# Rebalancing of the output projection's opening weight splits, earlier operand combinations for its products, and an earlier low-part step in the band-attention units

A Trainium2 kernel in raw Bass, reviewed for correctness before it was run.

## The reference

~~~python
import jax, jax.numpy as jnp
from jax import lax
import numpy as np
D_MODEL = 2048
BATCH = 1
SEQ = 1024
DEPTH = 1
CHUNK = 64
EPS = 1e-6
NEG_INF = -1e30
A_HEADS = 6
A_DK = 128
A_DV = 128
A_QF = A_HEADS * A_DK
A_WIDTH = A_HEADS * A_DV
B_HEADS = 5
B_DH = 128
B_WIDTH = B_HEADS * B_DH
B_PREV_CHUNKS = 8
B_BAND = B_PREV_CHUNKS + 1
REL_CLIP = 128
C_HEADS = 5
C_DK = 64
C_DV = 128
C_QK = C_HEADS * C_DK
C_WIDTH = C_HEADS * C_DV
ROPE_BASE = 10000.0
D_MIX = A_WIDTH + B_WIDTH + C_WIDTH
SPLIT_SIZES = (A_QF, A_QF, A_WIDTH, A_WIDTH,
               B_WIDTH, B_WIDTH, B_WIDTH, B_WIDTH,
               C_QK, C_QK, C_WIDTH, C_WIDTH)
D_IN = 2 * A_QF + 2 * A_WIDTH + 4 * B_WIDTH + 2 * C_QK + 2 * C_WIDTH
kernel_name = "hybrid_hgrn2_bandattn_retention"
def rmsnorm(x, gain):
    x32 = x.astype(jnp.float32)
    y = x32 * lax.rsqrt(jnp.mean(x32 * x32, axis=-1, keepdims=True) + EPS)
    return (y * gain.astype(jnp.float32)).astype(x.dtype)
def split_columns(t):
    parts, start = [], 0
    for size in SPLIT_SIZES:
        parts.append(t[..., start:start + size])
        start += size
    return parts
def hgrn2_group(q, f_logit, i, lb, gain):
    f32 = jnp.float32
    bsz, s, _ = q.shape
    n = s // CHUNK
    lb = lb.astype(f32)
    z = f_logit.astype(f32)
    log_f = jnp.logaddexp(jnp.log(lb), jnp.log1p(-lb) + jax.nn.log_sigmoid(z))
    k = (1.0 - lb) * jax.nn.sigmoid(-z)
    q = jax.nn.silu(q.astype(f32)) * (A_DK ** -0.5)
    def to_chunks(t, d):
        return t.reshape(bsz, n, CHUNK, A_HEADS, d).transpose(1, 0, 3, 2, 4)
    qc, kc, gc = to_chunks(q, A_DK), to_chunks(k, A_DK), to_chunks(log_f, A_DK)
    vc = to_chunks(i.astype(f32), A_DV)
    causal = jnp.tril(jnp.ones((CHUNK, CHUNK), dtype=bool))
    def step(state, inp):
        qn, kn, vn, gn = inp
        b = jnp.cumsum(gn, axis=2)
        b_last = b[:, :, -1:, :]
        o_inter = jnp.einsum('bhtk,bhkv->bhtv', qn * jnp.exp(b), state)
        diff = b[:, :, :, None, :] - b[:, :, None, :, :]
        decay = jnp.exp(jnp.where(causal[:, :, None], diff, -jnp.inf))
        scores = jnp.einsum('bhtsk,bhsk->bhts', qn[:, :, :, None, :] * decay, kn)
        o = o_inter + jnp.einsum('bhts,bhsv->bhtv', scores, vn)
        new_state = (jnp.exp(b_last[:, :, 0, :])[..., None] * state
                     + jnp.einsum('bhsk,bhsv->bhkv', kn * jnp.exp(b_last - b), vn))
        return new_state, o
    s0 = jnp.zeros((bsz, A_HEADS, A_DK, A_DV), f32)
    _, o = lax.scan(step, s0, (qc, kc, vc, gc))
    o = o * lax.rsqrt(jnp.mean(o * o, axis=-1, keepdims=True) + EPS) * gain.astype(f32)
    return o.transpose(1, 0, 3, 2, 4).reshape(bsz, s, A_WIDTH)
def band_attention_group(q, k, v, rel_bias):
    f32 = jnp.float32
    bsz, s, _ = q.shape
    n = s // CHUNK
    def to_chunks(t):
        return t.reshape(bsz, n, CHUNK, B_HEADS, B_DH).transpose(0, 3, 1, 2, 4)
    qc, kc, vc = to_chunks(q), to_chunks(k), to_chunks(v)
    pad = ((0, 0), (0, 0), (B_PREV_CHUNKS, 0), (0, 0), (0, 0))
    band_idx = jnp.arange(n)[:, None] + jnp.arange(B_BAND)[None, :]
    k_band = jnp.pad(kc, pad)[:, :, band_idx].reshape(bsz, B_HEADS, n, B_BAND * CHUNK, B_DH)
    v_band = jnp.pad(vc, pad)[:, :, band_idx].reshape(bsz, B_HEADS, n, B_BAND * CHUNK, B_DH)
    q_pos = jnp.arange(CHUNK)
    k_pos = jnp.arange(B_BAND * CHUNK) - B_PREV_CHUNKS * CHUNK
    rel = q_pos[:, None] - k_pos[None, :]
    bias = rel_bias[:, jnp.clip(rel, -REL_CLIP, REL_CLIP) + REL_CLIP].astype(f32)
    valid = (jnp.arange(n)[:, None] + jnp.arange(B_BAND * CHUNK)[None, :] // CHUNK) >= B_PREV_CHUNKS
    scores = jnp.einsum('bhnqd,bhnkd->bhnqk', qc, k_band, preferred_element_type=f32)
    scores = scores * (B_DH ** -0.5) + bias[None, :, None]
    scores = jnp.where(valid[None, None, :, None, :], scores, NEG_INF)
    p = jax.nn.softmax(scores, axis=-1)
    o = jnp.einsum('bhnqk,bhnkd->bhnqd', p.astype(v_band.dtype), v_band, preferred_element_type=f32)
    return o.transpose(0, 2, 3, 1, 4).reshape(bsz, s, B_WIDTH)
def apply_rotary(t, cos, sin):
    t1, t2 = t[..., :C_DK // 2], t[..., C_DK // 2:]
    c, s = cos[None, :, None, :], sin[None, :, None, :]
    return jnp.concatenate([t1 * c - t2 * s, t1 * s + t2 * c], axis=-1)
def retention_group(q, k, v, cos, sin):
    f32 = jnp.float32
    bsz, s, _ = q.shape
    n = s // CHUNK
    q = apply_rotary(q.astype(f32).reshape(bsz, s, C_HEADS, C_DK), cos, sin)
    k = apply_rotary(k.astype(f32).reshape(bsz, s, C_HEADS, C_DK), cos, sin) * (C_DK ** -0.5)
    def to_chunks(t, d):
        return t.reshape(bsz, n, CHUNK, C_HEADS, d).transpose(0, 3, 1, 2, 4)
    qc, kc = to_chunks(q, C_DK), to_chunks(k, C_DK)
    vc = to_chunks(v.astype(f32).reshape(bsz, s, C_HEADS, C_DV), C_DV)
    log_gamma = jnp.log1p(-jnp.exp2(-5.0 - jnp.arange(C_HEADS, dtype=f32)))
    pos = jnp.arange(CHUNK, dtype=f32)
    rel = pos[:, None] - pos[None, :]
    decay_mask = jnp.where(rel >= 0, jnp.exp(log_gamma[:, None, None] * jnp.maximum(rel, 0.0)), 0.0)
    scores = jnp.einsum('bhnik,bhnjk->bhnij', qc, kc) * decay_mask[None, :, None]
    o_intra = jnp.einsum('bhnij,bhnjv->bhniv', scores, vc)
    k_dec = kc * jnp.exp(log_gamma[:, None] * (CHUNK - 1 - pos)[None, :])[None, :, None, :, None]
    d_state = jnp.einsum('bhnjk,bhnjv->bhnkv', k_dec, vc)
    chunk_decay = jnp.exp(log_gamma * CHUNK)[None, :, None, None]
    def step(state, ds):
        return chunk_decay * state + ds, state
    s0 = jnp.zeros((bsz, C_HEADS, C_DK, C_DV), f32)
    _, prev_state = lax.scan(step, s0, d_state.transpose(2, 0, 1, 3, 4))
    prev_state = prev_state.transpose(1, 2, 0, 3, 4)
    q_dec = qc * jnp.exp(log_gamma[:, None] * (pos + 1.0)[None, :])[None, :, None, :, None]
    o = o_intra + jnp.einsum('bhnik,bhnkv->bhniv', q_dec, prev_state)
    o = o * lax.rsqrt(jnp.mean(o * o, axis=-1, keepdims=True) + EPS)
    return o.transpose(0, 2, 3, 1, 4).reshape(bsz, s, C_WIDTH)
def hybrid_layer(x, w_in, norm_gain, lb, hgrn_gain, rel_bias, w_out, cos, sin):
    h = rmsnorm(x, norm_gain)
    proj = jnp.einsum('bsd,de->bse', h, w_in)
    aq, af, ai, ag, bq, bk, bv, bg, cq, ck, cv, cg = split_columns(proj)
    ya = hgrn2_group(aq, af, ai, lb, hgrn_gain).astype(x.dtype) * jax.nn.silu(ag)
    yb = band_attention_group(bq, bk, bv, rel_bias).astype(x.dtype) * jax.nn.silu(bg)
    yc = retention_group(cq, ck, cv, cos, sin).astype(x.dtype) * jax.nn.silu(cg)
    y = jnp.concatenate([ya, yb, yc], axis=-1)
    return x + jnp.einsum('bse,ed->bsd', y, w_out)
def setup_inputs(seed: int = 0) -> dict:
    key = jax.random.key(seed)
    ks = jax.random.split(key, 8)
    x = jax.random.normal(ks[0], (BATCH, SEQ, D_MODEL), jnp.float32)
    w_in = jax.random.normal(ks[1], (DEPTH, D_MODEL, D_IN), jnp.float32) * D_MODEL ** -0.5
    norm_gain = 1.0 + 0.05 * jax.random.normal(ks[2], (DEPTH, D_MODEL), jnp.float32)
    lb_logits = 0.5 * jax.random.normal(ks[3], (DEPTH, A_QF), jnp.float32)
    hgrn_norm_gain = 1.0 + 0.05 * jax.random.normal(ks[4], (DEPTH, A_DV), jnp.float32)
    rel_bias = 0.1 * jax.random.normal(ks[5], (DEPTH, B_HEADS, 2 * REL_CLIP + 1), jnp.float32)
    w_out = jax.random.normal(ks[6], (DEPTH, D_MIX, D_MODEL), jnp.float32) * D_MIX ** -0.5
    final_gain = 1.0 + 0.05 * jax.random.normal(ks[7], (D_MODEL,), jnp.float32)
    return {"x": x, "w_in": w_in, "norm_gain": norm_gain, "lb_logits": lb_logits,
            "hgrn_norm_gain": hgrn_norm_gain, "rel_bias": rel_bias, "w_out": w_out,
            "final_gain": final_gain}
def reference(x, w_in, norm_gain, lb_logits, hgrn_norm_gain, rel_bias, w_out, final_gain):
    s = x.shape[1]
    lb_all = jnp.cumsum(jax.nn.softmax(lb_logits.astype(jnp.float32), axis=0), axis=0)
    lb_all = lb_all - lb_all[0:1]
    inv_freq = ROPE_BASE ** (-jnp.linspace(0.0, 1.0, C_DK // 2, dtype=jnp.float32))
    ang = jnp.arange(s, dtype=jnp.float32)[:, None] * inv_freq[None, :]
    cos, sin = jnp.cos(ang), jnp.sin(ang)
    for layer in range(DEPTH):
        x = hybrid_layer(x, w_in[layer], norm_gain[layer], lb_all[layer], hgrn_norm_gain[layer],
                         rel_bias[layer], w_out[layer], cos, sin)
    return rmsnorm(x, final_gain)
_drawn_inputs = setup_inputs
def setup_inputs(seed=0):
    import zlib
    import numpy as np
    out = dict(_drawn_inputs(seed))
    spreads = {}
    factors = {'hgrn_norm_gain': 3.414, 'rel_bias': 29.628}
    for name, (base, spread) in spreads.items():
        noise = np.random.default_rng([zlib.crc32(name.encode()), seed]).standard_normal(out[name].shape)
        drawn = base * np.exp(spread * noise) if base else spread * noise
        out[name] = __import__('jax').numpy.asarray(drawn.astype(out[name].dtype))
    for name, factor in factors.items():
        out[name] = (out[name] * factor).astype(out[name].dtype)
    return out
~~~

## The kernel before

This version passed the check below.

Parts that the change does not touch are left out, as marked.

~~~python
from contextlib import ExitStack
import numpy as np
import concourse.bass as bass
from concourse import mybir
F32 = mybir.dt.float32
F32R = mybir.dt.float32r
I8 = mybir.dt.int8
ALU = mybir.AluOpType
ACT = mybir.ActivationFunctionType
AX_X = mybir.AxisListType.X
P = 128
D_MODEL, SEQ = 2048, 1024
KB = D_MODEL // P
GRAN = 4
NG = KB // GRAN
BLK = SEQ // P
HALF = 512
EPS = 1e-6
NEG_INF = -1e30
SAFE = 40.0
A_HEADS, A_DK = 6, 128
B_HEADS, B_DH, B_BAND = 5, 128, 5
C_HEADS, C_DK = 5, 64
REL = 2 * 128 + 1
BAND = B_BAND * P
B0, C0 = A_HEADS, A_HEADS + B_HEADS
UNITS = A_HEADS + B_HEADS + C_HEADS
TB = 4 * A_HEADS
TC = TB + 4 * B_HEADS
TO = TC + 3 * C_HEADS
IN_PAIRS = 15
IN_TILES = 2 * IN_PAIRS
IN_STEPS = 7 * IN_PAIRS
IN_GRANULES = 2 * IN_STEPS
IN_RAWS = 6
STD = TO - IN_TILES
DIRECT = TO - 3
W0 = IN_GRANULES + NG * STD
A_FROM, A_EACH, B_FROM, B_EACH = -4, 20, 121, 12
A_LATE = 2
C_AT = [183, 192, 201, 210]
PAIRS, HK = D_MODEL // P // 2, KB // 2
# ... lines 43 to 45 left out
PRODUCTS = [
# ... lines 47 to 55 left out
IN_PRODUCTS = [M2, M5, M1, M6, M7, M3, M4]
STEPS = PAIRS * len(PRODUCTS)
OPEN = 4
GRANULES = 2 * STEPS
RAWS = 8
YSLOTS = 4
LEVELS = [64, 32, 16, 8, 4, 2, 1]
NL = len(LEVELS)
NM = NL - 1
WIDE = 2
ROWS = 32
A_M0, A_M1 = 6, 7
A_PARTS = 3
# ... lines 69 to 72 left out
PARTS_C = A_HEADS * A_PARTS
M0_O = M0_C + C_HEADS * C_M0
def shape_tables():
# ... lines 76 to 86 left out
    cos = np.tile(np.cos(ang).astype(np.float32).T, (4, 1))
    sin = np.tile(np.sin(ang).astype(np.float32).T, (4, 1))
# ... lines 89 to 98 left out
def build(nc, xT, wi, w, wo, gain, lbl, hgain, relb, fgain, ident_d, level_d, start_d, rot_d, dec_d, outT):
    y_dram = nc.dram_tensor("y_scratch", (UNITS, P, SEQ), F32, kind="Internal").ap()
    z_dram = nc.dram_tensor("z_scratch", (TO, P, SEQ), F32, kind="Internal").ap()
    rel_dram = nc.dram_tensor("rel_scratch", (B_HEADS, BAND + P), F32, kind="Internal").ap()
    with ExitStack() as ctx:
        def sb(name, shape, dt=F32):
            return ctx.enter_context(nc.sbuf_tensor(name, shape, dt))
        def sem(name):
            return ctx.enter_context(nc.semaphore(name))
# ... lines 108 to 121 left out
        w_lo = [sb(f"w_lo{q}", [P, GRAN, P], F32R) for q in range(NG)]
        w_sum = [over(f"w_sum{q}", [P, GRAN, P], w_at + q * row // 2) for q in range(NG)]
        arena_at = next_at()
        arena = sb("arena", [P, 16, SEQ])
        in_hi = [over(f"in_hi{t}", [P, HK, HALF], arena_at + 8 * t * row, F32R) for t in range(2)]
        in_lo = [over(f"in_lo{t}", [P, HK, HALF], arena_at + (8 * t + 4) * row, F32R) for t in range(2)]
        x_first = over("x_first", [P, HK, HALF], arena_at + 8 * row)
        sq_first = over("sq_first", [P, HK, HALF], arena_at + 12 * row)
        rstd_at = next_at()
        rstd = sb("rstd", [P, SEQ])
        ident = sb("ident", [P, P])
        ones = sb("ones", [P, P], F32R)
        part_at = next_at()
        part_hi = sb("part_hi", [P, HALF], F32R)
        part_lo = sb("part_lo", [P, HALF], F32R)
        stage = sb("stage", [P, SEQ])
        x_even = over("x_even", [P, SEQ], part_at)
        x_entry = [x_even, stage]
        in_raws = [over(f"in_raw{m}", [P, HALF], (at + 15 * row, at + 31 * row, rstd_at)[m // 2] + m % 2 * row // 2)
                   for m in range(IN_RAWS)]
        level = sb("level", [P, NL - WIDE, P], I8)
        gain_sb = sb("gain_sb", [P, KB])
        fgain_sb = sb("fgain_sb", [P, KB])
        hgain_sb = sb("hgain_sb", [P, 1])
        lb_all = sb("lb_all", [P, 4, A_HEADS])
        lb_now = sb("lb_now", [P, 4, 1])
        end_dec = sb("end_dec", [P, BLK])
        row_max = sb("row_max", [P, 2, 1])
        row_sum = sb("row_sum", [P, 2, 1])
        row_inv = sb("row_inv", [P, 2, 1])
        wait_pad = sb("wait_pad", [P, 1])
        land_pad = sb("land_pad", [P, 8])
        eps_sb = sb("eps_sb", [P, 1])
        arena_r = over("arena_r", [P, 16, SEQ], arena_at, F32R)
        def arr(n):
            return arena[:, n, :]
        ones_f32 = stage[:, 0:P]
        def blocks(n):
            return arena[:, n, :].rearrange("p (c t) -> p c t", c=BLK)
        T2, GATE, VT, V, Y, ST, KDT, QE = range(8)
        K, LV1, LV0, B, T3, T1, Q, SC = range(8, 16)
        BQ, BK, BP0, BP1, BT0, BT1, BIAS = Q, K, B, LV0, LV1, SC, ST
        BQH, BKH = T3, KDT
        CQK, CK, CQD, CSC, CST, CKT, CCOS, CSIN, CDEC = Q, K, B, LV0, LV1, SC, ST, KDT, QE
# ... lines 166 to 169 left out
        LV = [LV0, LV1]
        bias = arena[:, BIAS, 0:BAND]
        BP, BT = [BP0, BP1], [BT0, BT1]
        dec = arena[:, CDEC, 0:2 * P + 2]
        scan_mask = sb("scan_mask", [P, HALF], I8)
        def half(n):
            return slice(n * HALF, n * HALF + HALF)
        def score_at(p):
            return P if p + 1 >= B_BAND else 0
        def in_raw_buf(m):
            return in_raws[m % IN_RAWS][:, :].rearrange("p (k t) -> p k t", k=GRAN)
        def wslot(n):
            return n % NG
        U_ROWS = [p // 2 + KB * (p % 2) for p in range(IN_PAIRS - 1)] + [7]
        V_ROWS = [23, 8, 24, 9, 25, 10, 26, 11, 27, 12, 28, 13, 29, 14, 30]
# ... lines 185 to 193 left out
        ACC = [CQK, CK, CKT, CDEC, CQD, CSC, CST, V, T3, VT, CCOS, CSIN, T1, T2, GATE, Y]
        def acc(p, c):
            return arena[:, ACC[2 * p + c[0]], half(c[1])]
        prj = [ctx.enter_context(nc.psum_tensor(f"prj{n}", [P, SEQ], F32)) for n in range(2)]
        mix = [ctx.enter_context(nc.psum_tensor(f"mix{n}", [P, SEQ], F32)) for n in range(2)]
# ... lines 199 to 336 left out
        IN_COMBS = HK * (len(IN_PRODUCTS) - 1)
# ... lines 338 to 345 left out
        SQUARED = [0, 2, 3]
# ... lines 347 to 349 left out
        H_ROWS = list(range(KB - 3)) + [KB - 1, KB - 3, KB - 2]
# ... lines 351 to 357 left out
        IN_ONE = NG // 2 * IN_PAIRS * 5
# ... lines 359 to 377 left out
        def std_used(g):
            return IN_GRANULES + NG * (g - IN_TILES + 1)
        def two_terms(n):
            return len(PRODUCTS[n // 2 // PAIRS][0]) == 2
        first_sum = min(n for n in range(2 * OPEN, GRANULES) if two_terms(n))
        def y_terms(idx):
            return PRODUCTS[idx // HK + 1][2]
        def y_count(idx):
            return 16 * sum(len(y_terms(e)) for e in range(idx % YSLOTS, idx + 1, YSLOTS))
        Y_COMBS = HK * (len(PRODUCTS) - 1)
        def combs_at(v):
            if OPEN <= v < PAIRS:
                return [2 * (v - OPEN), 2 * (v - OPEN) + 1]
            return [v] if PAIRS <= v < Y_COMBS else []
        def squares_at(v):
            j, p = divmod(v, PAIRS)
            if j == 4:
                return [(p, C21)]
            if j == 5:
                return [(p, C12)] + ([(p - 1, C22)] if p > 0 else [])
            if j == 6:
                return [(PAIRS - 1, C22) if p == 0 else (p - 1, C11)]
            return [(PAIRS - 1, C11)] if v == STEPS else []
        squares = [(v, p, c) for v in range(STEPS + 1) for p, c in squares_at(v)]
        last_square = [max(q for q, sq in enumerate(squares) if sq[2][1] == n) for n in range(2)]
        first_square = [min(q for q, sq in enumerate(squares) if sq[2][1] == n) for n in range(2)]
        def step_used(s):
            return W0 + (OPEN + s + 1 if s < OPEN else 2 * s + 2)
        block = ctx.enter_context(nc.Block())
        XS = [T1, T2, T3, GATE]
        SQ = [VT, V]
        YS = [T3, CCOS, CSIN, VT]
        @block.sync
        def _(sp):
# ... lines 412 to 435 left out
            def load_x(k):
                if k == HK - 1:
                    sp.wait_ge(z_even[HK - 1], 32)
                if k == KB - 1:
                    sp.wait_ge(w_split, IN_GRANULES)
                sp.wait_ge(x_row_sem(k), x_row_free(k))
                sp.dma_start(x_row(k), xT[k]).then_inc(x_row_sem(k), 16)
# ... lines 443 to 446 left out
            def load_std_w(n):
                g, q = divmod(n - IN_GRANULES, NG)
                sp.wait_ge(w_used, n + 1 - NG)
                sp.dma_start(w_sum[wslot(n)][:], w[g, :, q]).then_inc(w_in[wslot(n)], 16)
            def store_tile(g):
                sp.wait_ge(tile_evicted, g - IN_TILES + 1)
# ... lines 453 to 520 left out
            def load_open_w(n):
                sp.wait_ge(w_used, W0 + n + 1 - NG)
                sp.dma_start(w_sum[wslot(W0 + n)][:], wo[n % OPEN, PRODUCTS[0][0][0], n // OPEN]
                             ).then_inc(w_in[wslot(W0 + n)], 16)
            def load_raw(n):
                j, p = divmod(n // 2, PAIRS)
                for m, ab in zip(raw_of[n], PRODUCTS[j][0]):
                    if m >= RAWS:
                        sp.wait_ge(w_split, W0 + raw_granule[m - RAWS] + 1)
                    sp.dma_start(raw_buf(m), wo[p, ab, n % 2]).then_inc(raw_in[m % RAWS], 16)
            def load_comb(idx):
# ... lines 532 to 557 left out
            load_residual(2, 1, x2_in)
            load_raw(2 * OPEN + 4)
            load_raw(2 * OPEN + 5)
            load_residual(3, 1, x2_in)
            load_raw(2 * OPEN + 6)
            load_raw(2 * OPEN + 7)
            load_comb(2)
            load_comb(3)
            sp.wait_ge(comb_lo, HK)
            sp.wait_ge(y_stored, 16 * (UNITS + 1))
            for p in range(OPEN, PAIRS):
                load_residual(p, 1, x2_in)
            more_combs = {8: (4, 5), 9: (6, 7)}
            more_combs.update({s: (s - 2,) for s in range(10, Y_COMBS + 2)})
            for s in range(PAIRS, STEPS):
                load_raw(2 * s)
                load_raw(2 * s + 1)
                for idx in more_combs.get(s, ()):
                    load_comb(idx)
                if s < 2 * PAIRS:
                    load_residual(s - PAIRS, 0, x1_in)
            for c in range(2 * KB):
                n, t = 1 - c // KB, c % KB
                sp.wait_ge(out_ready, c + 1)
                sp.dma_start(outT[t][:, half(n)], acc(t // 2, (t % 2, n))).then_inc(out_stored, 16)
            sp.wait_ge(out_stored, 2 * 16 * KB)
            sp.wait_ge(y_stored, 16 * (UNITS + 1))
        @block.gpsimd
        def _(pool):
            nc.gpsimd.memset(ones_f32, 1.0).then_inc(ones_ready, 1)
            nc.gpsimd.memset(eps_sb[:], EPS).then_inc(ones_ready, 1)
            pool.wait_ge(ones_ready, 2)
            nc.gpsimd.tensor_tensor(ones[:], ones_f32, ones_f32, ALU.mult).then_inc(ones_ready, 1)
            pool.wait_ge(ones_ready, 3)
            for n in in_sums:
                a, b = in_raw_of[n]
                for m in (a, b):
                    pool.wait_ge(raw_in[m % IN_RAWS], in_raw_count(m))
                if n >= NG:
                    pool.wait_ge(w_used, n + 1 - NG)
                sign = IN_PRODUCTS[in_step(n)[0] // IN_PAIRS][1]
                nc.gpsimd.tensor_tensor(w_sum[wslot(n)][:], in_raw_buf(a), in_raw_buf(b),
                                        ALU.add if sign > 0 else ALU.subtract).then_inc(in_wsum, 1)
            pool.wait_ge(w_split, IN_ONE)
            for n in range(IN_ONE, IN_GRANULES):
                m = in_raw_of[n][0]
                pool.wait_ge(in_w_hi, n + 1)
                nc.gpsimd.tensor_tensor(w_lo[wslot(n)][:], in_raw_buf(m), w_hi[wslot(n)][:].bitcast(F32),
                                        ALU.subtract).then_inc(w_split, 1)
            for n in range(IN_GRANULES, W0 + 2 * OPEN):
                q, done = wslot(n), n - IN_GRANULES
                pool.wait_ge(w_in[q], 16 * (done // NG + 1))
                nc.gpsimd.tensor_scalar(w_hi[q][:], w_sum[q][:], 1.0, None, ALU.mult).then_inc(w_hi_done, 1)
                pool.wait_ge(w_hi_done, done + 1)
                nc.gpsimd.tensor_tensor(w_lo[q][:], w_sum[q][:], w_hi[q][:].bitcast(F32),
                                        ALU.subtract).then_inc(w_split, 1)
            for n in range(first_sum, GRANULES):
                a, b = raw_of[n]
                for m in (a, b):
                    pool.wait_ge(raw_in[m % RAWS], raw_count(m))
                sign = PRODUCTS[n // 2 // PAIRS][1]
                nc.gpsimd.tensor_tensor(raw_buf(a), raw_buf(a), raw_buf(b), ALU.add if sign > 0 else ALU.subtract
                                        ).then_inc(wsum_done, 1)
        @block.tensor
        def _(pe):
            def nothing():
                pass
            def in_product(n, rows):
# ... lines 626 to 629 left out
                for i in rows:
                    pe.wait_ge(in_comb_lo, HK * j + (i + 1 if j == 0 else HK))
                    for wt, mv in ((w_hi, in_hi), (w_hi, in_lo), (w_lo, in_hi)):
                        last = nc.tensor.matmul(
                            out, wt[wslot(n)][:, i % GRAN, :], mv[j % 2][:, i, :],
                            start=(i == 0 and wt is w_hi and mv is in_hi),
                            stop=(i == HK - 1 and wt is w_lo))
                last.then_inc(w_used, 1)
# ... lines 638 to 898 left out
            def granule(n, s, q):
                pe.wait_ge(w_split, W0 + n + 1)
                product(n, s, range(GRAN * q, GRAN * q + GRAN)).then_inc(w_used, 1)
            for p in range(OPEN):
# ... lines 903 to 906 left out
            for p in range(OPEN):
                pe.wait_ge(w_split, W0 + OPEN + p + 1)
                product(OPEN + p, p, range(GRAN, HK - 1))
            for p in range(OPEN):
# ... lines 911 to 923 left out
        def _(act):
# ... lines 925 to 948 left out
            def copy_v(fills):
                act.wait_ge(filled[0], fills)
                nc.scalar.activation(arr(V), mix[0][:], ACT.Copy).then_inc(drained[0], 1)
            def part_high(src):
                nc.scalar.activation(part_hi[:], src, ACT.Copy).then_inc(parts_hi, 1)
            def load_bias(i):
                act.dma_start(bias, bass.AP(tensor=rel_dram.tensor, offset=i * (BAND + P),
# ... lines 956 to 964 left out
            def in_w_high(n):
# ... lines 966 to 972 left out
                if n >= NG:
                    act.wait_ge(w_used, n + 1 - NG)
                nc.scalar.activation(w_hi[wslot(n)][:], src, ACT.Copy).then_inc(in_w_hi, 1)
            def gain_of(idx, n):
                k = HK * in_terms(idx)[n][0] + idx % HK
# ... lines 978 to 1026 left out
            def evict_until(slot):
                while pe_slot["next"] < DIRECT and 2 * NG * (pe_slot["next"] - IN_TILES + 1) <= slot:
# ... lines 1029 to 1031 left out
                    if g > IN_TILES:
                        act.wait_ge(z_stored, 16 * (g - IN_TILES))
                    nc.scalar.activation(stage[:], prj[std_pair(g)][:], ACT.Copy).then_inc(tile_evicted, 1)
            def a_z_first(u):
                act.wait_ge(z_clamped, u + 1)
# ... lines 1037 to 1105 left out
            h_high(12)
            act.wait_ge(w_used, IN_GRANULES)
            load_z(2, VT, z2_in)
            qe_exp_of(0)
            h_high(13)
            def a_unit(u):
# ... lines 1112 to 1149 left out
                act.wait_ge(filled[1], A_M1 * u + 5)
                nc.scalar.activation(arr(KDT), mix[1][:], ACT.Copy).then_inc(drained[1], 1)
                copy_v(A_M0 * u + 5)
                evict_until(b + 17)
# ... lines 1154 to 1171 left out
            def b_high(i):
                for n, (src, dst) in enumerate(((BQ, BQH), (BK, BKH))):
                    act.wait_ge(bq_ready, 2 * i + n + 1)
                    nc.scalar.activation(arena_r[:, dst, :], arr(src), ACT.Copy).then_inc(bq_high, 1)
            for u in range(A_HEADS):
                a_unit(u)
# ... lines 1178 to 1184 left out
            def b_unit(i):
# ... lines 1186 to 1194 left out
                for n in range(BLK + 2):
# ... lines 1196 to 1211 left out
                    if 1 <= n <= BLK:
                        width = min(n, B_BAND) * P
                        act.wait_ge(filled[1], M1_B + B_M1 * i + 2 * n - 1)
                        nc.scalar.activation(arr(BT[(n - 1) % 2])[:, 0:width], mix[1][:, 0:width],
                                             ACT.Copy).then_inc(drained[1], 1)
                    if n == 5:
                        sigmoid_exp(2 * A_HEADS + i)
# ... lines 1219 to 1228 left out
            def partner(i):
                act.wait_ge(cq_ready, i + 1)
                for t1 in (0, C_DK):
# ... lines 1232 to 1234 left out
                    nc.scalar.activation(arena[t2:end, T3, :], arena[t1:t2, CQK, :],
                                         ACT.Copy).then_inc(c_partner, 1)
            def scaled_k(i):
                act.wait_ge(c_rot, i + 1)
# ... lines 1239 to 1241 left out
            def c_unit(i):
# ... lines 1243 to 1256 left out
                evict_until(b + 2)
                if not late:
                    load_z(TC + 3 * i + 4, VT, z2_in)
                else:
                    sigmoid(m)
                norm_first(1, M1_C + C_M1 * i + 3, m + 1, A_HEADS + i)
                if not late:
                    scaled_k(i + 1)
                    if i < C_HEADS - 3:
                        act.wait_ge(silu_done, m + 1)
                        load_z(TC + 3 * i + 5, T1, z1_in)
                norm_second(A_HEADS + i + 1)
                norm_ln(0, M0_C + C_M0 * i + 3, 16 * (C0 + i) + 16)
                norm_exp(0, M0_C + C_M0 * i + 3)
                evict_until(b + 6)
                if late:
                    store_y(UNITS - 2)
                    partner(i + 1)
                    scaled_k(i + 1)
            def load_y(i):
                if i >= 4:
                    act.wait_ge(comb_lo, i - 3)
                act.dma_start(arr(YS[i % 4])[:, half(0)], y_dram[i][:, half(1)]).then_inc(yl_in[i % 4], 16)
                if i + HK < UNITS - 1:
                    act.dma_start(arr(YS[i % 4])[:, half(1)], y_dram[i + HK][:, half(1)]
                                  ).then_inc(yl_in[i % 4], 16)
            def first_hi(i):
                act.wait_ge(comb_sum, i + 1)
                act.wait_ge(w_used, W0 - NG + 1)
                nc.scalar.activation(slot(mv_hi, 0, i), arr(YS[i % 4])[:, half(0)], ACT.Copy
                                     ).then_inc(comb_hi, 1)
            partner(0)
            act.wait_ge(filled[1], M1_C)
            for zeroed in (CK, CST):
                nc.scalar.activation(arena[C_DK:P, zeroed, :].rearrange("p (c t) -> p c t", c=BLK),
                                     ident[C_DK:P, None, :].to_broadcast([P - C_DK, BLK, P]), ACT.Copy,
                                     scale=0.0).then_inc(c_zeroed, 1)
            scaled_k(0)
# ... lines 1295 to 1300 left out
            copy_v(M0_C + C_M0 * i + 1)
            load_y(3)
            for n in range(4):
                first_hi(n)
            for n in range(4, HK):
                load_y(n)
            norm_first(1, M1_C + C_M1 * i + 3, m, A_HEADS + i)
            norm_second(A_HEADS + i + 1)
            sigmoid(m, GATE)
            for n in range(4, HK - 1):
                first_hi(n)
            norm_ln(0, M0_C + C_M0 * i + 3, 16 * UNITS)
            norm_exp(0, M0_C + C_M0 * i + 3)
            store_y(UNITS - 1)
            first_hi(HK - 1)
            def comb_high(idx):
                act.wait_ge(comb_sum, HK + idx + 1)
                if len(y_terms(idx)) == 2:
                    src = mix[0][:, half(idx % 2)]
                else:
                    src = y_buf(idx, 0)
                act.wait_ge(w_used, step_used(PAIRS * (idx // HK) - 1) if idx >= HK else W0 - NG + 2)
                nc.scalar.activation(slot(mv_hi, idx // HK + 1, idx % HK), src, ACT.Copy).then_inc(comb_hi, 1)
            def w_high(n):
                if two_terms(n):
                    act.wait_ge(wsum_done, n - first_sum + 1)
                else:
                    act.wait_ge(raw_in[raw_of[n][0] % RAWS], raw_count(raw_of[n][0]))
                act.wait_ge(w_used, W0 + n + 1 - NG)
                nc.scalar.activation(w_hi[wslot(W0 + n)][:], raw_buf(raw_of[n][0]), ACT.Copy).then_inc(wo_hi, 1)
            def square(q):
                v, p, c = squares[q]
# ... lines 1333 to 1335 left out
                nc.scalar.activation(rstd[:, half(q % 2)], acc(p, c), ACT.Square).then_inc(fsq_ready, 1)
            def final_rms(n, done):
                act.wait_ge(fss_ready, done + 1)
                inv_rms(mix[0][:, half(n)], mix[0][:, half(n)], D_MODEL,
                        (fin_log, 1, done + 1)).then_inc(fin_rstd, 1)
            for v in range(STEPS):
                for idx in combs_at(v):
# ... lines 1343 to 1354 left out
        def _(dve):
# ... lines 1356 to 1368 left out
            def silu_clamp(m, at=T2):
                ts(arr(at), arr(T1), -SAFE, None, ALU.max).then_inc(silu_clamped, 1)
            def silu_landed(t, m):
                landed(t, T1, z1_in, m + 1).then_inc(z_scaled, 1)
# ... lines 1373 to 1397 left out
            def in_w_low(n):
                dve.wait_ge(in_w_hi, n + 1)
                src = w_sum[wslot(n)][:] if in_two(n) else in_raw_buf(in_raw_of[n][0])
                tt(w_lo[wslot(n)][:], src, w_hi[wslot(n)][:].bitcast(F32), ALU.subtract).then_inc(w_split, 1)
            def in_comb_add(idx):
                if len(in_terms(idx)) == 2:
# ... lines 1404 to 1464 left out
            def tables():
                dve.wait_ge(const_in, 112)
                nc.vector.tensor_copy(level[:], level_f32).then_inc(masks_ready, 1)
                nc.vector.tensor_copy(scan_mask[:], start_f32).then_inc(masks_ready, 1)
                tt(lb_all[:, 0, :], lb_all[:, 3, :], lb_all[:, 3, :], ALU.subtract).then_inc(start_dve, 1)
                nc.vector.tensor_copy(rel_wide_row[:, 0:REL - 2], relrow[:, 1:REL - 1]).then_inc(rel_wide, 1)
                nc.vector.tensor_copy(rel_wide_row[:, REL - 2:BAND + P],
                                      relrow[:, REL - 1:REL].to_broadcast([B_HEADS, BAND + P - REL + 2])
                                      ).then_inc(rel_wide, 1)
            def bounds():
                dve.wait_ge(lb_exp, 1)
                nc.vector.reciprocal(lb_all[:, 1, :], lb_all[:, 0, :]).then_inc(start_dve, 1)
                dve.wait_ge(start_dve, 2)
                tt(lb_all[:, 2, :], lb_all[:, 0, :], lb_all[:, 1, :], ALU.mult).then_inc(start_dve, 1)
# ... lines 1479 to 1481 left out
                ts(lb_all[:, 1, :], lb_all[:, 0, :], -1.0, 1.0, ALU.mult, ALU.add).then_inc(start_dve, 1)
                ts(lb_all[:, 2, :], lb_all[:, 0, :], 0.0, None, ALU.is_equal).then_inc(start_dve, 1)
            def lv_view(n, size):
                return arr(n).rearrange("p (a h t) -> p a h t", h=2, t=size)
# ... lines 1486 to 1507 left out
            def near_mult(u):
                dve.wait_ge(near_exp, u + 1)
                near = arr(LV0)[:, 0:HALF]
                tt(near, near, lv_view(Q, 1)[:, :, 1, 0], ALU.mult).then_inc(near_prod, 1)
                dve.wait_ge(near_prod, 2 * u + 1)
                tt(near, near, lv_view(K, 1)[:, :, 0, 0], ALU.mult).then_inc(near_prod, 1)
            def part_low(src, use):
                dve.wait_ge(parts_hi, use + 1)
                tt(part_lo[:], src, part_hi[:].bitcast(F32), ALU.subtract).then_inc(parts_split, 1)
            def near_drain(u):
                dve.wait_ge(filled[0], A_M0 * u + 4)
                dve.wait_ge(drained[1], A_M1 * u + 4)
                nc.vector.memset(wait_pad[:], 0.0)
                odd = blocks(SC).rearrange("p c (t two) -> p c t two", two=2)[:, :, :, 1]
                mask = level[:, NM - WIDE:NM - WIDE + 1, 1::2].to_broadcast([P, BLK, P // 2])
                nc.vector.copy_predicated(odd, mask, mix[0][:, 0:HALF].rearrange(
                    "p (c t) -> p c t", c=BLK)).then_inc(drained[0], 1)
            def lv_drain(u, n):
                m, size = n % 2, LEVELS[n]
                dve.wait_ge(filled[m], (A_M0 * u + 1 + n // 2) if m == 0 else (A_M1 * u + 2 + n // 2))
                dve.wait_ge(drained[1 - m], (A_M1 * u + 1 + n // 2) if m == 0 else (A_M0 * u + 1 + n // 2))
                if n < WIDE:
                    for early in range(0, P, 2 * size):
                        late = early + size
                        for odd in range(2):
                            row = early + size * odd
                            last = nc.vector.tensor_copy(blocks(SC)[early:early + size, odd::2, late:late + size],
                                                         mixb(m)[row:row + size, odd::2, late:late + size])
                    last.then_inc(drained[m], 1)
                    return
                nc.vector.memset(wait_pad[:], 0.0)
                mask = level[:, n - WIDE:n - WIDE + 1, :].to_broadcast([P, BLK, P])
                nc.vector.copy_predicated(blocks(SC), mask, mixb(m)).then_inc(drained[m], 1)
            def a_head(u):
                nc.vector.tensor_copy(lb_now[:], lb_all[:, :, u:u + 1]).then_inc(lb_copied, 1)
                dve.wait_ge(z0_in, 16 * (u + 1))
                ts(arr(LV1), arr(K), -SAFE, None, ALU.max).then_inc(z_clamped, 1)
                dve.wait_ge(z_clamped, u + 1)
                ts(arr(LV0), arr(K), SAFE, 0.0, ALU.add, ALU.min).then_inc(z_under, 1)
                dve.wait_ge(z1_in, 16 * (2 * u + 1))
                silu_clamp(2 * u, Q)
            def a_logf(u):
                dve.wait_ge(z_loglb, u + 1)
# ... lines 1551 to 1561 left out
            def a_scan(u):
                dve.wait_ge(logf_ready, u + 1)
                for half in range(2):
                    cols = slice(half * HALF, half * HALF + HALF)
                    nc.vector.tensor_tensor_scan(arr(B)[:, cols], scan_mask[:], arr(LV0)[:, cols], 0.0,
                                                 ALU.mult, ALU.add).then_inc(b_ready, 1)
            def kd_diff_of(u):
# ... lines 1569 to 1654 left out
            for v in range(IN_STEPS):
# ... lines 1656 to 1671 left out
                if v == IN_STEPS - 1:
                    dve.wait_ge(w_split, IN_GRANULES)
                    nc.vector.tensor_copy(rstd[:], mix[1][:]).then_inc(rstd_ready, 1)
                    lv_mult(0, 0)
                in_accumulate(v)
# ... lines 1677 to 1700 left out
            def b_block(i, p):
# ... lines 1702 to 1711 left out
                dve.wait_ge(p_exp, BLK * i + p + 1)
                nc.vector.reciprocal(row_inv[:, m, :], row_sum[:, m, :]).then_inc(p_inv, 1)
                dve.wait_ge(p_inv, BLK * i + p + 1)
                ts(arr(BP[m])[:, 0:w], arr(BP[m])[:, 0:w], row_inv[:, m, :], None,
                   ALU.mult).then_inc(p_ready, 1)
            def b_out(i, p):
                if p == 0:
                    dve.wait_ge(y_stored, 16 * (B0 + i) + 16)
                dve.wait_ge(filled[1], M1_B + B_M1 * i + 2 * p + 2)
                nc.vector.tensor_copy(blocks(Y)[:, p, :], mixb(1)[:, 5, :]).then_inc(drained[1], 1)
            def b_qk(i):
                landed(TB + 4 * i, BQ, z0_in, A_HEADS + i + 1).then_inc(bq_ready, 1)
                landed(TB + 4 * i + 1, BK, z3_in, i + 1).then_inc(bq_ready, 1)
            def b_low(i):
                for n, (lo, hi) in enumerate(((BQ, BQH), (BK, BKH))):
                    dve.wait_ge(bq_high, 2 * i + n + 1)
                    tt(arena_r[:, lo, :], arr(lo), arena_r[:, hi, :].bitcast(F32), ALU.subtract).then_inc(bq_low, 1)
            def b_mask(i):
                dve.wait_ge(bias_in, 16 * i + 16)
                nc.vector.memset(bias[0:P // 2, 0:P // 2], NEG_INF).then_inc(bias_ready, 1)
                nc.vector.memset(bias[P // 2:P, BAND - P // 2:BAND], NEG_INF).then_inc(bias_ready, 1)
            def b_unit(i):
                last = i == B_HEADS - 1
                dve.wait_ge(bias_ready, 2 * i + 2)
                for n in range(BLK + 2):
                    if n == BLK + 1:
                        if last:
                            landed(TC, CQK, z0_in, A_HEADS + B_HEADS + 1).then_inc(cq_ready, 1)
                        else:
                            b_qk(i + 1)
                    if n >= 2:
                        b_out(i, n - 2)
                    if n < BLK:
                        b_block(i, n)
                    if n == 3:
                        landed(TB + 4 * i + 3, T1, z1_in, 2 * A_HEADS + i + 1).then_inc(z_scaled, 1)
                    if n == 4:
                        dve.wait_ge(z_scaled, i + 1)
                        silu_clamp(2 * A_HEADS + i)
                    if n == 6:
                        landed(TB + 4 * i + 6 if not last else TC + 1, VT, z2_in, A_HEADS + i + 2
                               ).then_inc(v_ready, 1)
                    if n == BLK:
                        silu_finish(2 * A_HEADS + i, GATE, 1.0)
                if not last:
                    b_low(i + 1)
                    b_mask(i + 1)
                dve.wait_ge(silu_done, 2 * A_HEADS + i + 1)
                dve.wait_ge(drained[1], M1_B + B_M1 * (i + 1))
                tt(arr(Y), arr(Y), arr(GATE), ALU.mult).then_inc(y_ready, 1)
            landed(TB + 2, VT, z2_in, A_HEADS + 1).then_inc(v_ready, 1)
            b_qk(0)
            part_low(arr(T2)[:, 0:HALF], PARTS_C - 2)
            b_low(0)
            part_low(arr(T2)[:, HALF:SEQ], PARTS_C - 1)
            b_mask(0)
            a_finish_out(A_HEADS - 1)
            for i in range(B_HEADS):
                b_unit(i)
            def first_sums(first, end):
                for i in range(first, end):
                    cur = arr(YS[i % 4])
                    dve.wait_ge(yl_in[i % 4], 32 * (i // 4) + (32 if i < HK - 1 else 16))
                    other = cur[:, half(1)] if i < HK - 1 else arr(Y)[:, half(1)]
                    tt(cur[:, half(0)], cur[:, half(0)], other, ALU.subtract).then_inc(comb_sum, 1)
            def first_los(first, end):
                for i in range(first, end):
# ... lines 1779 to 1839 left out
            dve.wait_ge(cq_ready, C_HEADS)
            nc.vector.memset(land_pad[:, 6:7], 0.0).then_inc(tile_evicted, 1)
            rotate(i)
            q_decay(i)
            key_decay(i)
            evict(DIRECT + 1, VT).then_inc(v_ready, 1)
            dve.wait_ge(v_ready, B_HEADS + C_HEADS)
            nc.vector.memset(land_pad[:, 7:8], 0.0).then_inc(tile_evicted, 1)
            score_decay(i)
            first_sums(0, 3)
# ... lines 1850 to 1866 left out
            def weight_low(n):
                dve.wait_ge(wo_hi, n + 1 - 2 * OPEN)
                tt(w_lo[wslot(W0 + n)][:], raw_buf(raw_of[n][0]), w_hi[wslot(W0 + n)][:].bitcast(F32),
                   ALU.subtract).then_inc(w_split, 1)
            def comb_add(idx):
                dve.wait_ge(ys_in[idx % YSLOTS], y_count(idx))
                if idx >= 2:
                    dve.wait_ge(comb_lo, HK + idx - 1)
                if len(y_terms(idx)) == 2:
                    sign = PRODUCTS[idx // HK + 1][3]
                    tt(mix[0][:, half(idx % 2)], y_buf(idx, 0), y_buf(idx, 1),
                       ALU.add if sign > 0 else ALU.subtract).then_inc(comb_sum, 1)
                else:
                    nc.vector.memset(wait_pad[:], 0.0).then_inc(comb_sum, 1)
            def comb_low(idx):
                dve.wait_ge(comb_hi, HK + idx + 1)
                src = mix[0][:, half(idx % 2)] if len(y_terms(idx)) == 2 else y_buf(idx, 0)
                hi, lo = slot(mv_hi, idx // HK + 1, idx % HK), slot(mv_lo, idx // HK + 1, idx % HK)
                tt(lo, src, hi.bitcast(F32), ALU.subtract).then_inc(comb_lo, 1)
            def accumulate(s):
                j, p = divmod(s, PAIRS)
                dve.wait_ge(w_used, step_used(s))
                if j < 2:
                    arrived = (x2_in, x1_in)[j]
                    dve.wait_ge(arrived[p // 2], 16 + 64)
                else:
                    dve.wait_ge(acc_done, s - PAIRS + 1)
                updates = PRODUCTS[j][4]
                for c, sign in updates:
                    last = tt(acc(p, c), acc(p, c), bank(s), ALU.add if sign > 0 else ALU.subtract)
                last.then_inc(acc_done, 1)
            def add_square(q):
# ... lines 1899 to 1904 left out
                if q in first_square:
                    new = nc.vector.tensor_copy(out, rstd[:, half(q % 2)])
                else:
                    new = tt(out, mix[1][:, cols], rstd[:, half(q % 2)], ALU.add)
# ... lines 1909 to 1933 left out
            scale_half(0, 0, KB)
def layouts(x, w_in, norm_gain, lb_logits, hgrn_norm_gain, rel_bias, w_out, final_gain):
    sizes = [A_HEADS * A_DK] * 4 + [B_HEADS * B_DH] * 4 + [C_HEADS * C_DK] * 2 + [C_HEADS * P] * 2
    at = np.concatenate([[0], np.cumsum(sizes)])
# ... lines 1938 to 1958 left out
def kernel(**inputs):
# ... lines 1960 to 1964 left out
    args = [nc.dram_tensor(f"in_{name}", a.shape, mybir.dt.from_np(a.dtype), kind="ExternalInput").ap()
            for name, a in arrays.items()]
    out = nc.dram_tensor("outT", (KB, P, SEQ), F32, kind="ExternalOutput").ap()
# ... lines 1968 to 1972 left out
~~~

## The change

The change shortens stalls around the output projection. ScalarE takes over the high-part rounding of the last five opening weight granules, so GpSimd only forms their low parts. Each Strassen-style product's operand combinations, and the loads that feed them, run one step earlier, with two combinations at a product's first step and none at its last. In the band-attention units the low parts of the next head's q and k are formed before the last output block is drained, and the pad used for placeholder memsets gains separate columns so that paired combinations do not touch the same bytes.

~~~diff
--- before.py
+++ after.py
@@ -148,9 +148,9 @@
         end_dec = sb("end_dec", [P, BLK])
         row_max = sb("row_max", [P, 2, 1])
         row_sum = sb("row_sum", [P, 2, 1])
         row_inv = sb("row_inv", [P, 2, 1])
-        wait_pad = sb("wait_pad", [P, 1])
+        wait_pad = sb("wait_pad", [P, 3])
         land_pad = sb("land_pad", [P, 8])
         eps_sb = sb("eps_sb", [P, 1])
         arena_r = over("arena_r", [P, 16, SEQ], arena_at, F32R)
         def arr(n):
@@ -387,9 +387,12 @@
         Y_COMBS = HK * (len(PRODUCTS) - 1)
         def combs_at(v):
             if OPEN <= v < PAIRS:
                 return [2 * (v - OPEN), 2 * (v - OPEN) + 1]
-            return [v] if PAIRS <= v < Y_COMBS else []
+            i = v % PAIRS
+            if not PAIRS <= v < Y_COMBS or i == PAIRS - 1:
+                return []
+            return [v, v + 1] if i == 0 else [v + 1]
         def squares_at(v):
             j, p = divmod(v, PAIRS)
             if j == 4:
                 return [(p, C21)]
@@ -566,10 +569,10 @@
             sp.wait_ge(comb_lo, HK)
             sp.wait_ge(y_stored, 16 * (UNITS + 1))
             for p in range(OPEN, PAIRS):
                 load_residual(p, 1, x2_in)
-            more_combs = {8: (4, 5), 9: (6, 7)}
-            more_combs.update({s: (s - 2,) for s in range(10, Y_COMBS + 2)})
+            more_combs = {8: (4, 5, 6), 9: (7, 8)}
+            more_combs.update({s: (s - 1,) for s in range(10, Y_COMBS + 1)})
             for s in range(PAIRS, STEPS):
                 load_raw(2 * s)
                 load_raw(2 * s + 1)
                 for idx in more_combs.get(s, ()):
@@ -605,10 +608,11 @@
                 nc.gpsimd.tensor_tensor(w_lo[wslot(n)][:], in_raw_buf(m), w_hi[wslot(n)][:].bitcast(F32),
                                         ALU.subtract).then_inc(w_split, 1)
             for n in range(IN_GRANULES, W0 + 2 * OPEN):
                 q, done = wslot(n), n - IN_GRANULES
-                pool.wait_ge(w_in[q], 16 * (done // NG + 1))
-                nc.gpsimd.tensor_scalar(w_hi[q][:], w_sum[q][:], 1.0, None, ALU.mult).then_inc(w_hi_done, 1)
+                if n < W0 + 3:
+                    pool.wait_ge(w_in[q], 16 * (done // NG + 1))
+                    nc.gpsimd.tensor_scalar(w_hi[q][:], w_sum[q][:], 1.0, None, ALU.mult).then_inc(w_hi_done, 1)
                 pool.wait_ge(w_hi_done, done + 1)
                 nc.gpsimd.tensor_tensor(w_lo[q][:], w_sum[q][:], w_hi[q][:].bitcast(F32),
                                         ALU.subtract).then_inc(w_split, 1)
             for n in range(first_sum, GRANULES):
@@ -1272,8 +1276,13 @@
                 if late:
                     store_y(UNITS - 2)
                     partner(i + 1)
                     scaled_k(i + 1)
+            def open_high(n):
+                q, done = wslot(W0 + n), W0 + n - IN_GRANULES
+                act.wait_ge(w_in[q], 16 * (done // NG + 1))
+                act.wait_ge(w_hi_done, done)
+                nc.scalar.activation(w_hi[q][:], w_sum[q][:], ACT.Copy).then_inc(w_hi_done, 1)
             def load_y(i):
                 if i >= 4:
                     act.wait_ge(comb_lo, i - 3)
                 act.dma_start(arr(YS[i % 4])[:, half(0)], y_dram[i][:, half(1)]).then_inc(yl_in[i % 4], 16)
@@ -1309,10 +1318,15 @@
             sigmoid(m, GATE)
             for n in range(4, HK - 1):
                 first_hi(n)
             norm_ln(0, M0_C + C_M0 * i + 3, 16 * UNITS)
+            open_high(3)
             norm_exp(0, M0_C + C_M0 * i + 3)
+            open_high(4)
             store_y(UNITS - 1)
+            open_high(5)
+            open_high(6)
+            open_high(7)
             first_hi(HK - 1)
             def comb_high(idx):
                 act.wait_ge(comb_sum, HK + idx + 1)
                 if len(y_terms(idx)) == 2:
@@ -1516,9 +1530,9 @@
                 tt(part_lo[:], src, part_hi[:].bitcast(F32), ALU.subtract).then_inc(parts_split, 1)
             def near_drain(u):
                 dve.wait_ge(filled[0], A_M0 * u + 4)
                 dve.wait_ge(drained[1], A_M1 * u + 4)
-                nc.vector.memset(wait_pad[:], 0.0)
+                nc.vector.memset(wait_pad[:, 0:1], 0.0)
                 odd = blocks(SC).rearrange("p c (t two) -> p c t two", two=2)[:, :, :, 1]
                 mask = level[:, NM - WIDE:NM - WIDE + 1, 1::2].to_broadcast([P, BLK, P // 2])
                 nc.vector.copy_predicated(odd, mask, mix[0][:, 0:HALF].rearrange(
                     "p (c t) -> p c t", c=BLK)).then_inc(drained[0], 1)
@@ -1534,9 +1548,9 @@
                             last = nc.vector.tensor_copy(blocks(SC)[early:early + size, odd::2, late:late + size],
                                                          mixb(m)[row:row + size, odd::2, late:late + size])
                     last.then_inc(drained[m], 1)
                     return
-                nc.vector.memset(wait_pad[:], 0.0)
+                nc.vector.memset(wait_pad[:, 0:1], 0.0)
                 mask = level[:, n - WIDE:n - WIDE + 1, :].to_broadcast([P, BLK, P])
                 nc.vector.copy_predicated(blocks(SC), mask, mixb(m)).then_inc(drained[m], 1)
             def a_head(u):
                 nc.vector.tensor_copy(lb_now[:], lb_all[:, :, u:u + 1]).then_inc(lb_copied, 1)
@@ -1738,8 +1752,9 @@
                         if last:
                             landed(TC, CQK, z0_in, A_HEADS + B_HEADS + 1).then_inc(cq_ready, 1)
                         else:
                             b_qk(i + 1)
+                            b_low(i + 1)
                     if n >= 2:
                         b_out(i, n - 2)
                     if n < BLK:
                         b_block(i, n)
@@ -1753,9 +1768,8 @@
                                ).then_inc(v_ready, 1)
                     if n == BLK:
                         silu_finish(2 * A_HEADS + i, GATE, 1.0)
                 if not last:
-                    b_low(i + 1)
                     b_mask(i + 1)
                 dve.wait_ge(silu_done, 2 * A_HEADS + i + 1)
                 dve.wait_ge(drained[1], M1_B + B_M1 * (i + 1))
                 tt(arr(Y), arr(Y), arr(GATE), ALU.mult).then_inc(y_ready, 1)
@@ -1876,9 +1890,9 @@
                     sign = PRODUCTS[idx // HK + 1][3]
                     tt(mix[0][:, half(idx % 2)], y_buf(idx, 0), y_buf(idx, 1),
                        ALU.add if sign > 0 else ALU.subtract).then_inc(comb_sum, 1)
                 else:
-                    nc.vector.memset(wait_pad[:], 0.0).then_inc(comb_sum, 1)
+                    nc.vector.memset(wait_pad[:, 1 + idx % 2:2 + idx % 2], 0.0).then_inc(comb_sum, 1)
             def comb_low(idx):
                 dve.wait_ge(comb_hi, HK + idx + 1)
                 src = mix[0][:, half(idx % 2)] if len(y_terms(idx)) == 2 else y_buf(idx, 0)
                 hi, lo = slot(mv_hi, idx // HK + 1, idx % HK), slot(mv_lo, idx // HK + 1, idx % HK)
~~~

## The check

The check is the build for the chip, then a run in the instruction-level simulator with its race detector on. The run must end, and the outputs must be finite and agree with the reference within bounds. The ways it can end:

A. it passes
B. a data race: two accesses to the same memory (SBUF, PSUM or DRAM) that nothing orders, a PSUM bank conflict among them
C. a semaphore race: a wait that different increments can meet, or an increment or clear that is not ordered with a wait and can change what the wait sees
D. deadlock or hang: instructions wait on each other for ever, whether the build finds the cycle, the simulator stops, or the run times out
E. NaN or inf turns up in an output or on the way
F. wrong values: finite, but they differ from the reference by more than the check allows
G. a read of memory that was never written or still holds another tile's data, or an access out of bounds
H. the build refuses the kernel: no space, an operand or instruction that the hardware rules do not allow, or a check of the builder such as low-precision accumulation
I. the chip stops the program with an error

## The review, before the run

**Opening weights, counts.** W0 = 326 and IN_GRANULES = 210. Pool does the high part for n < 329, which is `done` 0..118 and gives 119 increments of `w_hi_done`. `open_high(3)` waits for `done` = 119, and calls 3..7 raise the count to 124. Pool's `wait_ge(w_hi_done, done + 1)` for n = 329..333 needs 120..124. ACT increments only after all earlier increments, so no wait can be met by the wrong engine.

**Opening weights, buffers.** `w_hi[q]` was last read by PE and Pool for granule n-4. `load_open_w` waits `w_used >= W0 + n + 1 - NG` before its DMA raises `w_in[q]`, and ACT waits on `w_in[q]`. Pool has dropped its own `w_in` wait but inherits it through ACT's increment. ACT's read of `w_sum` completes before Pool writes `w_lo`, so an overlay of the two would be safe. The next increment of the same `w_in[q]` needs PE to have used the granule, which follows ACT's wait.

**Opening weights, deadlock.**
- `open_high(4)` to `open_high(7)` need `w_used` 327..330, meaning PE has run opening granules 0..3.
- Those need `w_split` up to W0+4 and rows 0..3 of the first operand. Granule 3 comes from `open_high(3)`, which is earlier in ACT order.
- `load_y(7)` already waited `comb_lo >= 4` on ACT, so rows 0..3 are ready.
- PE's last normalisation fill precedes `norm_ln`. DVE's last normalisation work needs only `norm_exp`, which precedes `open_high(4)`.
- SP's waits on `comb_lo >= HK` and on the full `y_stored` stand after `load_raw` 12..15. The calls to `load_open_w` are in hidden lines, almost certainly before that point.

**Combination schedule.** The new `combs_at` gives 0..7 over v = 4..7. From v = 8 it gives [8k, 8k+1] at v = 8k, [v+1] for the next six steps, and nothing at 8k+7. That covers 8..47 once each, in order. `more_combs` loads 4, 5, 6 at s = 8, then 7, 8 at s = 9, then s-1 up to s = 48, again covering 4..47.

The last combination at step v is loaded at s = v+2, as before from v = 7 on, so the raw-weight waits that SP passes first are unchanged. If slot reuse waits for idx-4, that combination runs at v <= s-3, behind the raws already loaded. Product operands for idx = 8k and 8k+1 overwrite product k-1's slot, and `comb_high` still waits `step_used(8k-1)`.

**PSUM and the pad.** `comb_add` waits `comb_lo >= HK + idx - 1`, so idx-2 has finished with the same half of `mix[0]`; each half is one bank. The same wait orders memsets into `wait_pad[:, 1 + idx % 2]`. Adjacent one-term combinations now use different columns, and the drains use column 0. The pad grows by eight bytes per partition, which should fit.

**Band attention.** `b_low(i + 1)` now waits for `bq_high` before `b_out(i, 7)`. `b_high(i + 1)` needs `bq_ready` from `b_qk(i + 1)`, just before it on DVE. A cycle would need ACT to depend on the last `drained[1]` increment before reaching `b_high(i + 1)`. ACT's copy of the last transposed block depends on earlier drains only. `store_y` cannot stand before `b_high`, because the old order already had `b_low` ahead of `y_ready`. The q and k rows are already overwritten there, so no new overwrite arises.

**Numerics.** ACT Copy into float32r is the form `in_w_high` already uses, and `w_lo` takes the exact remainder of whatever high part was written.

**Least trust.** The blocking `open_high` calls in ACT's in-order stream deserve the least trust, together with the hidden placement of `load_open_w(4..7)` and of `b_high(i + 1)`. A fault there would be a deadlock.

Chances: A 83%, B 5%, C 2%, D 7%, E 0.5%, F 1%, G 0.5%, H 1%, I 0%.

Forecast: A

## The result

The version passed the check. It also gave the right result on a Trainium2 chip.

## An earlier try

An earlier version of this change failed with a data race:

~~~text
RaceCondition: Single-core race (core 0)
WRITE(wait_pad) without proper synchronization with prior op WRITE(wait_pad) which is DVE instruction #1447, but this WRITE is only synchronized with DVE instructions through #1440.
Prior Instruction I-20357 : DVE Memset wait:S[comb_lo]>=23 out=[dt.float32@wait_pad_set:[[1, 128], [1, 1]]] mode=Const constant=0  update:S[comb_sum]++1
Current Instruction I-20360 : DVE Memset wait:S[comb_lo]>=24 out=[dt.float32@wait_pad_set:[[1, 128], [1, 1]]] mode=Const constant=0  update:S[comb_sum]++1
~~~

From that version to this one:

~~~diff
--- before.py
+++ after.py
@@ -143,19 +143,19 @@
         gain_sb = sb("gain_sb", [P, KB])
         fgain_sb = sb("fgain_sb", [P, KB])
         hgain_sb = sb("hgain_sb", [P, 1])
         lb_all = sb("lb_all", [P, 4, A_HEADS])
         lb_now = sb("lb_now", [P, 4, 1])
         end_dec = sb("end_dec", [P, BLK])
         row_max = sb("row_max", [P, 2, 1])
         row_sum = sb("row_sum", [P, 2, 1])
         row_inv = sb("row_inv", [P, 2, 1])
-        wait_pad = sb("wait_pad", [P, 1])
+        wait_pad = sb("wait_pad", [P, 3])
         land_pad = sb("land_pad", [P, 8])
         eps_sb = sb("eps_sb", [P, 1])
         arena_r = over("arena_r", [P, 16, SEQ], arena_at, F32R)
         def arr(n):
             return arena[:, n, :]
         ones_f32 = stage[:, 0:P]
         def blocks(n):
             return arena[:, n, :].rearrange("p (c t) -> p c t", c=BLK)
         T2, GATE, VT, V, Y, ST, KDT, QE = range(8)
@@ -1525,37 +1525,37 @@
                 tt(near, near, lv_view(Q, 1)[:, :, 1, 0], ALU.mult).then_inc(near_prod, 1)
                 dve.wait_ge(near_prod, 2 * u + 1)
                 tt(near, near, lv_view(K, 1)[:, :, 0, 0], ALU.mult).then_inc(near_prod, 1)
             def part_low(src, use):
                 dve.wait_ge(parts_hi, use + 1)
                 tt(part_lo[:], src, part_hi[:].bitcast(F32), ALU.subtract).then_inc(parts_split, 1)
             def near_drain(u):
                 dve.wait_ge(filled[0], A_M0 * u + 4)
                 dve.wait_ge(drained[1], A_M1 * u + 4)
-                nc.vector.memset(wait_pad[:], 0.0)
+                nc.vector.memset(wait_pad[:, 0:1], 0.0)
                 odd = blocks(SC).rearrange("p c (t two) -> p c t two", two=2)[:, :, :, 1]
                 mask = level[:, NM - WIDE:NM - WIDE + 1, 1::2].to_broadcast([P, BLK, P // 2])
                 nc.vector.copy_predicated(odd, mask, mix[0][:, 0:HALF].rearrange(
                     "p (c t) -> p c t", c=BLK)).then_inc(drained[0], 1)
             def lv_drain(u, n):
                 m, size = n % 2, LEVELS[n]
                 dve.wait_ge(filled[m], (A_M0 * u + 1 + n // 2) if m == 0 else (A_M1 * u + 2 + n // 2))
                 dve.wait_ge(drained[1 - m], (A_M1 * u + 1 + n // 2) if m == 0 else (A_M0 * u + 1 + n // 2))
                 if n < WIDE:
                     for early in range(0, P, 2 * size):
                         late = early + size
                         for odd in range(2):
                             row = early + size * odd
                             last = nc.vector.tensor_copy(blocks(SC)[early:early + size, odd::2, late:late + size],
                                                          mixb(m)[row:row + size, odd::2, late:late + size])
                     last.then_inc(drained[m], 1)
                     return
-                nc.vector.memset(wait_pad[:], 0.0)
+                nc.vector.memset(wait_pad[:, 0:1], 0.0)
                 mask = level[:, n - WIDE:n - WIDE + 1, :].to_broadcast([P, BLK, P])
                 nc.vector.copy_predicated(blocks(SC), mask, mixb(m)).then_inc(drained[m], 1)
             def a_head(u):
                 nc.vector.tensor_copy(lb_now[:], lb_all[:, :, u:u + 1]).then_inc(lb_copied, 1)
                 dve.wait_ge(z0_in, 16 * (u + 1))
                 ts(arr(LV1), arr(K), -SAFE, None, ALU.max).then_inc(z_clamped, 1)
                 dve.wait_ge(z_clamped, u + 1)
                 ts(arr(LV0), arr(K), SAFE, 0.0, ALU.add, ALU.min).then_inc(z_under, 1)
                 dve.wait_ge(z1_in, 16 * (2 * u + 1))
@@ -1885,19 +1885,19 @@
             def comb_add(idx):
                 dve.wait_ge(ys_in[idx % YSLOTS], y_count(idx))
                 if idx >= 2:
                     dve.wait_ge(comb_lo, HK + idx - 1)
                 if len(y_terms(idx)) == 2:
                     sign = PRODUCTS[idx // HK + 1][3]
                     tt(mix[0][:, half(idx % 2)], y_buf(idx, 0), y_buf(idx, 1),
                        ALU.add if sign > 0 else ALU.subtract).then_inc(comb_sum, 1)
                 else:
-                    nc.vector.memset(wait_pad[:], 0.0).then_inc(comb_sum, 1)
+                    nc.vector.memset(wait_pad[:, 1 + idx % 2:2 + idx % 2], 0.0).then_inc(comb_sum, 1)
             def comb_low(idx):
                 dve.wait_ge(comb_hi, HK + idx + 1)
                 src = mix[0][:, half(idx % 2)] if len(y_terms(idx)) == 2 else y_buf(idx, 0)
                 hi, lo = slot(mv_hi, idx // HK + 1, idx % HK), slot(mv_lo, idx // HK + 1, idx % HK)
                 tt(lo, src, hi.bitcast(F32), ALU.subtract).then_inc(comb_lo, 1)
             def accumulate(s):
                 j, p = divmod(s, PAIRS)
                 dve.wait_ge(w_used, step_used(s))
                 if j < 2:
~~~

## Which parts matter

Each of these was run through the same check:

- the change without its part at lines 152 to 152 (from `wait_pad = sb("wait_pad", [P, 1])`) of the kernel before: was refused by the build ("IndexError: slice (Some(1), Some(2), None) for dimension 1 is out of range [0, 1] for [128, 1] /   line 1982, in kernel: build(nc, *args, out) /   line 1368, in build: @block.vector")
- the change without its part at lines 1757 to 1880 (from `b_low(i + 1)`) of the kernel before: read memory that it had not written, or went out of bounds ("RuntimeError: Attempt to read data for sbuf tensor arena (id: 25) accessed memory that's potentially conflicting with /   - arena_r_71 (line 111, ")

## Why

The comparison with the earlier try settles the pad. HK is 8, so `dve.wait_ge(comb_lo, HK + idx - 1)` turns the reported waits of 23 and 24 into idx 16 and idx 17. The new `combs_at(16)` returns `[16, 17]`, the two combinations at the first step of a product. Both take the one-term branch, whose memset is a placeholder that carries the `comb_lo` wait and the `comb_sum` increment.

A count of 24 on `comb_lo` needs idx 15's low part, but says nothing of idx 16's memset. The tool agrees: the second write was ordered only "through #1440" and the first is "#1447". With a single column, both memsets wrote the same bytes. Both write the constant 0.0 and no printed line reads the pad, yet the detector refuses these two unordered writes on one engine.

With `wait_pad[:, 1 + idx % 2:2 + idx % 2]`, idx 16 uses column 1 and idx 17 uses column 2. A column returns at idx + 2 at the earliest. There the existing wait suffices, through this chain:
- the memset of idx raises `comb_sum`;
- `comb_high(idx)` waits `HK + idx + 1` on it and raises `comb_hi`;
- `comb_low(idx)` waits for that and raises `comb_lo`;
- `comb_add(idx + 2)` waits `comb_lo >= HK + idx + 1`.

The two drains keep column 0. The same argument orders the halves of `mix[0]` for two-term combinations. Leaving the pad at `[P, 1]` was refused by the build with an IndexError on slice (1, 2).

The second left-out run puts back the late `b_low(i + 1)`, and the change's early call stays, so each following head gets two calls. `b_low` reads `arr(lo)` through `arena` and writes `arena_r[:, lo, :]` over the same bytes. A second call would read as `arena` what was last written as `arena_r`. The refusal names a read of `arena` conflicting with `arena_r_71`, though not the instruction, so the tie to the second call is an inference. In the passing version there is one call per head, after `b_qk(i + 1)`. That run also restored the whole-pad memset at line 1880, so it does not test the memset alone.

The split of `w_hi_done` between two engines holds by counts. W0 is 326 and IN_GRANULES is 210. GpSimd now gives 119 increments, for n up to 328. `open_high(3)` has `done` 119 and waits `act.wait_ge(w_hi_done, done)`. ScalarE therefore cannot raise the count before GpSimd's last increment, and GpSimd's wait for 120 can be met only by ScalarE. Without that wait, an early ScalarE increment could meet GpSimd's wait for its own high part (not run). `w_hi[q]` is free because ScalarE waits on `w_in[q]`, and `load_open_w` waits `w_used` at `W0 + n + 1 - NG` before the load.

No cycle forms on ScalarE. In code order `open_high(7)` stands before `first_hi(HK - 1)`. It needs `load_open_w(7)`, which waits for `w_used` 330, the fourth opening granule. Granules 4 to 7 are multiplied over `range(GRAN, HK - 1)`, and row 7 comes later, in lines left out. A call for a ninth granule, `open_high(8)`, placed there would need `w_used` 331, the fifth granule. That granule needs row 7 from `first_hi(7)`, which stands after the call on the same engine, so ScalarE would wait for itself (not run).

The lists agree: `combs_at` yields 0 to 47 once each in order, and `more_combs` loads 4 to 47 in the same order. The scheduling and `open_high` parts were not run alone. The passing run, not the printed code, covers their hidden waits.

## On a chip

Nothing shown tells whether the ScalarE Copy rounds to float32r exactly as the GpSimd multiply did. By the code it should matter little, since `w_lo` subtracts whatever high part was written. The version is reported right on a Trainium2 chip; nothing shown says that this covers every timing.

## The review in hindsight

The forecast was right. The deciding step on the place that had really broken was "The same wait orders memsets into `wait_pad[:, 1 + idx % 2]`. Adjacent one-term combinations now use different columns". It rests on "`comb_lo >= HK + idx - 1`, so idx-2 has finished", which is the distance the two columns need. The claim on `w_hi_done`, that ACT increments only after all earlier increments, also follows from the printed wait and counts.

The review gave least trust to the blocking `open_high` calls and to the hidden placement of `load_open_w(4..7)` and `b_high(i + 1)`, and said that a fault there would be a deadlock. The passing run shows none, and the failing runs shown concern other places, the pad and the doubled `b_low`. One omission is real. For band attention it argued order, deadlock and that no new overwrite arises. It did not note that `b_low` overwrites its own input through `arena_r`, so that the late call had to go once the early one was added. The printed `tt(arena_r[:, lo, :], arr(lo), ...)` shows this.

## What to carry to other kernels

When a schedule puts two trips back to back where one stood before, recheck every buffer they share, a dummy pad included. If the guard proves only that trip idx - 2 is finished and nothing else orders the two trips, the buffer needs at least two slots, used in turn, or a wait or an explicit drain between the writes, and two unordered writes of the same constant on VectorE still count as a race to the detector. When a step that overwrites its own input is moved, make sure that the old call is gone. When two engines raise a counting semaphore in turn, work out the exact value at the handover and make the second engine wait for it, directly or through a chain of waits, before it increments.
